# A change to a kernel

A Trainium2 kernel in raw Bass. Each change is traced through the code before it is run; then its result is given, and at the end why.

## The inputs

From the reference program:

~~~python
D_MODEL = 1024
BATCH = 1
SEQ = 256
DEPTH = 1
D_MIX = D_MODEL
GLA_HEADS = 4
GLA_DV = (D_MIX // 2) // GLA_HEADS
GLA_DK = GLA_DV // 2
GLA_LOWRANK = 16
GLA_TAU = 16.0
GLA_CHUNK = 16
ATT_HEADS = 8
ATT_HD = (D_MIX - GLA_HEADS * GLA_DV) // ATT_HEADS
DILATIONS = ((128, 1), (512, 4), (2048, 16))
ATT_BLOCK = 128
N_GROUPS = 4
EXPERTS_PER_GROUP = 8
N_EXPERTS = N_GROUPS * EXPERTS_PER_GROUP
TOP_K = 2
D_FF_EXPERT = 512
MOE_BLOCK = 128
EPS = 1e-6
GLA_QK = GLA_HEADS * GLA_DK
GLA_V = GLA_HEADS * GLA_DV
ATT_W = ATT_HEADS * ATT_HD
IN_SIZES = (GLA_QK, GLA_QK, GLA_V, GLA_V, GLA_LOWRANK, ATT_W, ATT_W, ATT_W)
IN_SPLITS = tuple(sum(IN_SIZES[:i + 1]) for i in range(len(IN_SIZES) - 1))
IN_COLS = sum(IN_SIZES)
CTX_LEN = 256
GRID_W = 64
CHUNK = 64
HG_DK = 128
HG_HEADS = D_MODEL // HG_DK
HG_DV = D_MODEL // HG_HEADS
HG_FDIM = HG_HEADS * HG_DK
HG_VDIM = HG_HEADS * HG_DV
ML_HEADS = 4
ML_DV = D_MODEL // ML_HEADS
ML_DK = ML_DV // 2
ML_QKDIM = ML_HEADS * ML_DK
def setup_inputs(seed=0):
    out = dict(first_inputs(seed))
    for name, value in second_inputs(seed + 1).items():
        if name != "x":
            out[name + "_2"] = value
    return out
def setup_inputs(seed=0):
    import zlib
    import numpy as np
    out = dict(_drawn_inputs(seed))
    spreads = {}
    factors = {'router_group_b': 6.566,
     'router_expert_b': 3.429,
     'ctx_2': 2.771,
     'b_ada_2': 2.693,
     'norm1_g_2': 8.0,
     'norm2_g_2': 11.787,
     'hg_lb_logits_2': 6.852,
     'hg_norm_g_2': 8.0,
     'ml_conv_b_2': 64.0,
     'ml_norm_g_2': 44.694,
     'b_group_2': 20.003,
     'b_router_2': 46.504,
     'final_norm_g_2': 7.995,
     'ml_conv_w_2': 6.702}
    for name, (base, spread) in spreads.items():
        noise = np.random.default_rng([zlib.crc32(name.encode()), seed]).standard_normal(out[name].shape)
        drawn = base * np.exp(spread * noise) if base else spread * noise
        out[name] = jnp.asarray(drawn.astype(out[name].dtype))
    for name, factor in factors.items():
        out[name] = (out[name] * factor).astype(out[name].dtype)
    return out
~~~

## The kernel

This version passes the check below. Parts that the changes do not touch are left out, as marked.

~~~python
from contextlib import ExitStack, contextmanager
import concourse.bass as bass
from concourse import mybir
ALU = mybir.AluOpType
ACT = mybir.ActivationFunctionType
AX_X = mybir.AxisListType.X
F32 = mybir.dt.float32
I32 = mybir.dt.int32
U8 = mybir.dt.uint8
P = 128
D = 1024
T = 256
TT = T // P
KD = D // P
EPS = 1e-6
BANK = 512
LEVELS = (1, 2, 4, 8, 16, 32, 64)
GH, GDK, GDV, GLR = 4, 64, 128, 16
AH, AHD = 8, 64
HH, HDK, HDV = 8, 128, 128
MH, MDK, MDV = 4, 128, 256
GRID_W = 64
CONV_W = 5
NE, NG, EPG = 32, 4, 8
# ... lines 25 to 30 left out
        self.sem, self.n = sem, 0
# ... lines 32 to 38 left out
def phase(nc, tag):
    sems = []
    with ExitStack() as st:
        def sb(name, shape, dt=F32):
            return st.enter_context(nc.sbuf_tensor(tag + name, shape, dt))
        def sem(name):
            sems.append(nc.alloc_semaphore(tag + name))
            return sems[-1]
# ... lines 47 to 49 left out
def setup(nc, stack):
    c = Core()
    c.nc = nc
    def sb(name, shape, dt=F32):
        return stack.enter_context(nc.sbuf_tensor(name, shape, dt))
    c.ring = sb("weight_ring", [P, 6, KD * FF])
    c.h = sb("residual", [P, TT, D])
    c.ident = sb("ident", [P, P])
    c.ones = sb("ones", [P, P])
    c.neg_half = sb("neg_half", [P, 16])
# ... lines 60 to 62 left out
    c.hsq = sb("residual_squares", [P, TT])
# ... lines 64 to 68 left out
    c.egain, c.eshift = (sb("expert_" + x, [P, 2, KD]) for x in ("gain", "shift"))
    c.ps = stack.enter_context(nc.psum_tensor("ps", [P, 8, BANK], F32))
# ... lines 71 to 73 left out
    def arrivals(tag, n):
        return [stack.enter_context(nc.semaphore(f"{tag}{i}")) for i in range(n)]
    c.s_e1, c.s_e2 = arrivals("experts_1_in", 7), arrivals("experts_2_in", 10)
    c.s_m2 = arrivals("mixer_2_in", 4)
    c.s_small = stack.enter_context(nc.semaphore("small_in"))
    c.s_gain = stack.enter_context(nc.semaphore("expert_gain_in"))
    c.rowb = sb("router_bias_row", [P, 2 * NE])
    c.lbl = sb("hg_bounds", [P, 2, 2, HH])
    c.states = sb("ctx_states", [P, 2 * D + 2 * MH * (MDV + 1)])
    c.S = c.states[:, 0:2 * D].rearrange("p (d n) -> p d n", d=2)
    c.C = c.states[:, 2 * D:].rearrange("p (d a n) -> p d a n", d=2, a=MH)
    c.s_lg = stack.enter_context(nc.semaphore("logits_done"))
    c.s_ctx_x = stack.enter_context(nc.semaphore("ctx_x_in"))
    c.s_ctx_w = arrivals("ctx_w_in", 2)
    return c
SMALL, GAIN = 16 * 21, 16 * 2
# ... lines 90 to 116 left out
def load_one(c, sp, sems, u, which, W, e=None, third=None):
# ... lines 118 to 120 left out
        src = W[2][0, e].rearrange("o (p k) f -> p o (k f)", k=KF)
    else:
        src = W[which][0, e].rearrange("o (p k) f -> p o (k f)", k=KD)
# ... lines 124 to 130 left out
def row_view(ap, a, b, parts=P):
    return ap[0:1, a:b].to_broadcast([parts, b - a])
PT_GROUPS = [(it, jt, half) for it in range(TT) for jt in range(it + 1) for half in range(2)]
def mixer1(c, t, mod):
    nc, ps, h = c.nc, c.ps, c.h
    with phase(nc, "m1_") as (st, sb, sem):
        NLV = len(LEVELS) + 1
        NP_ = 2 * D // BANK
        n = sb("n", [P, TT, D])
        nT = sb("nT", [P, KD, T])
        sq = sb("sq", [P, D])
        gcol = sb("gcol", [P, KD])
        stat = sb("stat", [P, 2, 16])
# ... lines 144 to 148 left out
        home, at = {}, 0
# ... lines 150 to 156 left out
        gv = sb("gv", [P, TT, 512])
# ... lines 158 to 161 left out
        M = sb("M", [P, 2, 2, T])
        AT = sb("AT", [P, GH, 4, P])
        cnt, add = (home[x].rearrange("p (t n) -> p t n", t=TT) for x in ("cnt", "add"))
# ... lines 165 to 170 left out
        catG, catA = nT[:, 0:4], nT[:, 4:8]
# ... lines 172 to 174 left out
        pick = sb("mod_pick", [P, 32])
# ... lines 176 to 181 stand in the diff
        Mf = M[:].rearrange("p x c n -> p (x c n)")
        dist, part = Mf[:, 0:T].bitcast(I32), Mf[:, T:2 * T].bitcast(I32)
        junk = Dl[:].rearrange("p x c n -> p (x c n)")
        s_x, s_gain, s_lrw, s_gn = [sem(f"x_in{i}") for i in range(TT)], sem("gain_in"), sem("lowrank_in"), sem("gla_gain_in")
# ... lines 186 to 188 left out
        s_sq, s_stat, s_rstd, s_n = sem("squares"), sem("stat"), sem("rstd"), sem("normed")
        s_tr, s_nTa, s_nTd = sem("transposed"), sem("nT_even"), sem("nT_odd")
# ... lines 191 to 193 left out
        s_A, s_Atk = sem("A_done"), sem("A_taken")
        s_og, s_ostat, s_orstd = sem("o_gla_done"), sem("o_stat"), sem("o_rstd")
        s_S, s_Stk, s_sub, s_exp, s_P = (sem(x) for x in ("S_done", "S_taken", "S_shifted", "S_exp", "P_ready"))
        s_PT, s_PTe, s_pv, s_pvtk = (sem(x) for x in ("PT_done", "PT_ready", "pv_done", "pv_taken"))
# ... lines 198 to 203 stand in the diff
               [("N", 4, 0), ("N", 4, 1), ("N", 5, 0), ("N", 5, 1)]
# ... lines 205 to 253 left out
        def _(pool):
# ... lines 255 to 264 left out
            pool.wait_ge(s_stat, 1)
            pool.wait_ge(s_zero, 1)
            pool.tensor_tensor(stat[:, 1, 0:TT], stat[:, 0, 0:TT], c.neg_half[:, 0:TT], ALU.pow).then_inc(s_rstd, 1)
            for tt in range(TT):
                pool.iota((dist, part)[tt], [[-1, T]], base=tt * P, channel_multiplier=1).then_inc(s_dist, 1)
# ... lines 270 to 282 stand in the diff
            pe.wait_ge(s_n, 2)
            for b in range(4):
# ... lines 285 to 287 left out
                last.then_inc(s_tr, 1)
            def project(j, ks=range(KD)):
                kind, x, i = jobs[j]
                bank = 4 + j % 2
# ... lines 292 to 334 left out
            def weighted_values():
                pe.wait_ge(s_PTe, len(PT_GROUPS))
                pe.wait_ge(s_evac, NJ)
                for hh in range(4):
                    for it in range(TT):
                        for jt in range(it + 1):
                            for par in range(2):
                                a = 2 * hh + par
                                p = PT1[:, a, :] if jt else PT0[:, a, it * P:(it + 1) * P]
                                at = (hh % 2) * T + it * P
# ... lines 345 to 383 left out
            def mod_total():
                pe.wait_ge(s_mptk, 1)
                for q in range(4):
                    last = pe.matmul(ps[:, 6, q * KD:(q + 1) * KD], mpart[:, q * P:(q + 1) * P], pick[:, 0:KD],
                                     start=False, stop=(q == 3), skip_group_check=True)
                last.then_inc(s_msum, 1)
            def merge(tt, half, ks):
                for k in ks:
# ... lines 392 to 397 stand in the diff
# ... lines 398 to 446 left out
            for tt in range(TT):
                pe.wait_ge(s_cat, tt + 1)
                for k in range(4):
                    last = pe.transpose(ps[:, 2 + tt, k * P:(k + 1) * P], n[:, tt, k * P:(k + 1) * P], c.ident[:])
                last.then_inc(s_ctr, 1)
            for tt in range(TT):
# ... lines 453 to 458 stand in the diff
            nonc = dict(allow_slow_non_contiguous=True)
            act.dma_start(gcol[:], t["norm1_g"].rearrange("o (k p) -> p (o k)", p=P), **nonc).then_inc(s_gain, 16)
# ... lines 461 to 465 left out
            act.wait_ge(s_x[1], 16)
            act.activation(junk, h[:, 1, :], ACT.Square, accum_out=stat[:, 0, 1:2]).then_inc(s_sq, 1)
            act.wait_ge(s_rstd, 1)
# ... lines 469 to 475 left out
            def take(j):
                kind, x, i = jobs[j]
                bank = 4 + j % 2
                act.wait_ge(s_proj, j + 1)
                if kind == "T":
                    dst = (aqT, akT)[x][:, i, :] if x < 2 else (qT, kT)[i // 2][:, i % 2, :]
                    scale = GDK ** -0.5 if x == 2 and i < 2 else 1.0
# ... lines 483 to 525 left out
            act.activation(mpart[:], ps[:, 7, :], ACT.Copy).then_inc(s_mptk, 1)
# ... lines 527 to 531 left out
            level(6)
# ... lines 533 to 538 stand in the diff
            act.wait_ge(s_msum, 1)
            for r in range(2):
                ins = act.activation(c.modc[:, r, :].rearrange("p (i q) -> p q i", q=4),
                                     ps[:, 6, 0:4 * KD].rearrange("p (q i r) -> p q i r", q=4, r=2)[:, :, :, r], ACT.Copy)
            ins.then_inc(s_modc, 1)
# ... lines 544 to 549 stand in the diff
            dve.memset(w_lr[:], 0.0).then_inc(s_lrz, 1)
            dve.memset(w_gate[:], 0.0).then_inc(s_lrz, 1)
            dve.memset(mcs[:], 0.0).then_inc(s_mz, 1)
            dve.wait_ge(s_x[0], 16)
            dve.tensor_tensor_reduce(sq[:], h[:, 0, :], h[:, 0, :], 1.0, 0.0, ALU.mult, ALU.add, stat[:, 0, 0:1]).then_inc(s_sq, 1)
            dve.wait_ge(s_sq, 2)
            dve.tensor_scalar(stat[:, 0, 0:TT], stat[:, 0, 0:TT], 1.0 / D, EPS, ALU.mult, ALU.add).then_inc(s_stat, 1)
            dve.wait_ge(s_rstd, 1)
            dve.tensor_scalar(n[:, 0, :], h[:, 0, :], stat[:, 1, 0:1], None, ALU.mult).then_inc(s_n, 1)
# ... lines 559 to 667 left out
            dve.tensor_scalar(stat[:, 0, 0:8], stat[:, 0, 0:8], 1.0 / GDV, EPS, ALU.mult, ALU.add).then_inc(s_ostat, 1)
            dve.wait_ge(s_orstd, 1)
            dve.wait_ge(s_gn, 16)
            for i2 in range(TT):
                o = n[:, i2, 0:512].rearrange("p (a n) -> p a n", a=4)
# ... lines 673 to 683 stand in the diff
    ps = c.ps
# ... lines 685 to 710 left out
    half = c.ctx_w
    brow = sb("ctx_bias_row", [1, 2, 256])
    big = c.ctx_big
    xc = big[:].rearrange("p (t d) -> p t d", t=TT)
# ... lines 715 to 720 left out
    wideF = wide[:].rearrange("p a n -> p (a n)")
    XW = T + 2
    Xc = wideF[:, 0:2 * XW + 2]
    Fb = wideF[:, 0:2 * XW].rearrange("p (x n) -> p x n", x=2)
    Kc = sq[:, 0:512].rearrange("p (x n) -> p x n", x=2)
# ... lines 726 to 732 stand in the diff
    mend = sb("ctx_mend", [MH, 2, 1])
    nmend = sb("ctx_nmend", [MH, 2, 1])
# ... lines 735 to 743 stand in the diff
    s_pad, s_cv, s_sg, s_kc, s_kd = (sem("ctx_" + a) for a in ("padded", "conv", "conv_sig", "keys", "hg_keys"))
# ... lines 745 to 755 left out
    def pool_start(pool):
        pool.wait_ge(c.s_small, SMALL)
# ... lines 758 to 779 stand in the diff
                mm = pe.transpose(ps[:, b, q * P:(q + 1) * P], xc[:, tt, k * P:(k + 1) * P], c.ident[:])
            mm.then_inc(s_xt, 1)
    def act_rows(act):
        act.wait_ge(s_gm, 2)
        for b in range(4):
            act.wait_ge(s_xt, b + 1)
            for k in (2 * b, 2 * b + 1):
                ins = act.activation(nT[:, k, :], ps[:, b, (k % 2) * T:(k % 2 + 1) * T], ACT.Identity,
                                     scale=mcol[:, 0, k:k + 1], bias=c.modc[:, 1, k:k + 1])
            ins.then_inc(s_n, 1)
# ... lines 790 to 813 left out
    def pe_early(pe, i):
        for what, g in early[i]:
            kind, a = groups[g]
            if what == "gate_cols":
                pe.wait_ge(s_ex, 2)
                o = pe_bank(pe, what, g, 6)
                for tile in range(TT):
                    for d in range(2):
                        at = (tile * 2 + d) * MH
# ... lines 823 to 926 left out
        link = lambda ins: c.vch(dve, ins)
        link(dve.memset(Vm[:, :, MDV:VW], 1.0))
        dve.memset(Xc, 0.0).then_inc(s_pad, 1)
    def dve_step(dve, i):
        link = lambda ins: c.vch(dve, ins)
# ... lines 932 to 976 left out
        if i in at_step and groups[at_step[i]][0] in ("mk", "hf"):
# ... lines 978 to 991 left out
            else:
# ... lines 993 to 996 left out
                for j in range(2):
# ... lines 998 to 1000 left out
                    link(dve.tensor_tensor_scan(fs, fs, c.ones[:, 0:1].to_broadcast([P, T]), 1.0, ALU.mult, ALU.mult))
                    beside = Fb[:, j, 2:T + 2] if d == 0 else Fb[:, j, 0:T]
                    ins = dve.scalar_tensor_tensor(K[:, j, :], K[:, j, :], c.oml[:, d, h1:h1 + 1], beside, ALU.mult, ALU.mult)
# ... lines 1004 to 1010 stand in the diff
def moe(c, t, w, last):
    nc, ps, h = c.nc, c.ps, c.h
    with phase(nc, w["tag"]) as (st, sb, sem):
        NR = NG + NE
        STATIC = NE - 2
        SETS = w["sets"]
        TURNS = STATIC // SETS
        mod, ready = w.get("mod"), w.get("ready")
        gain, shift = c.egain, c.eshift
        if mod is not None:
            gate_m = sb("gate_m", [P, 256])
# ... lines 1022 to 1028 stand in the diff
            sq = sb("sq", [P, D])
# ... lines 1030 to 1042 stand in the diff
        ibx = sb("iota_b", [1, MAXBLK - NE])
# ... lines 1044 to 1051 left out
        both = sb("both", [P, TT, NE])
# ... lines 1053 to 1076 left out
        xT = sb("xT", [P, KD, SLOTS])
# ... lines 1078 to 1084 stand in the diff
        s_first, s_uph, s_tot = [sem(f"first_half_in{j}") for j in range(2)], sem("half_up_done"), sem("totals_done")
        s_sq, s_stat, s_rstd, s_n = sem("squares"), sem("stat"), sem("rstd"), sem("normed")
# ... lines 1087 to 1094 stand in the diff
        downs = [c.ring[:, 2, :], c.ring[:, 5, :]] + ([third[:, 2, :]] if SETS == 3 else []) + [c.states[:, 0:KD * FF]]
        ONCE = SETS == 2
        DOWNS = len(downs) - ONCE
        LEAD = DOWNS - SETS
# ... lines 1099 to 1106 left out
        s_g, s_gT, s_Gt, s_xT, s_Gw = (sem(x) for x in ("g_ready", "gT_ready", "Gt_ready", "xT_ready", "Gw_ready"))
# ... lines 1108 to 1113 left out
        def count(eng):
            eng.wait_ge(s_table, 1)
            return eng.value_load(npair_i[0:1, 0:1], min_val=1, max_val=(MAXBLK - STATIC) // 2)
# ... lines 1117 to 1125 stand in the diff
                             W[2][0, e].rearrange("o (p k) f -> p o (k f)", k=KF)).then_inc(s_w2[down_at(i)], 16)
            def load_expert(i):
                u, e, done = i % SETS, bass.ds(i, 1), i - SETS + 1
                if done == 1:
                    for half in range(2):
                        sp.wait_ge((s_uph, s_up)[half], 1)
                        cs = slice(half * KD * FF // 2, (half + 1) * KD * FF // 2)
                        for which in range(2):
                            sp.dma_start(c.ring[:, which, cs].rearrange("p (o n) -> p o n", o=1),
                                         W[which][0, e].rearrange("o (p k) f -> p o (k f)", k=KD)[:, :, cs]).then_inc((s_first, sems)[half][which], 16)
# ... lines 1136 to 1145 left out
            if mod is not None:
                for m in range(4):
                    at = 5 * D + m * 256
# ... lines 1149 to 1182 left out
                m2_load(c, sp, t, 2)
# ... lines 1184 to 1194 stand in the diff
# ... lines 1195 to 1197 left out
            if x is not None:
                x.pool_start(pool)
            if last:
                pool.wait_ge(s_stat, 1)
                pool.tensor_tensor(stat[:, 1, 0:TT], stat[:, 0, 0:TT], c.neg_half[:, 0:TT], ALU.pow).then_inc(s_rstd, 1)
# ... lines 1203 to 1206 left out
            link(pool.tensor_scalar(stat[:, 1, 2:4], c.rowb[:, 0:TT], EPS, None, ALU.mult))
            pool.wait_ge(s_out, 2)
            link(pool.tensor_scalar(stat[:, 0, 2:4], stat[:, 0, 2:4], 1.0 / D, None, ALU.mult))
            link(pool.tensor_tensor(stat[:, 1, 2:4], stat[:, 1, 2:4], stat[:, 0, 2:4], ALU.add))
# ... lines 1211 to 1235 stand in the diff
                              start=True, stop=False, skip_group_check=True)
                mm.then_inc(s_comb, 1)
            if x is not None:
# ... lines 1239 to 1333 left out
# ... lines 1334 to 1360 stand in the diff
                x.act_rows(act)
            act.wait_ge(s_vd, 1)
            act.activation(gate[:, 1, :], gate[:, 0, :], ACT.Exp).then_inc(s_ve, 1)
            gated = ACT.Silu if x is None else ACT.Sigmoid
            act.activation(act_g[:], c.ones[:], gated).then_inc(s_y, 1)
            def expert(i):
                known = isinstance(i, int)
                act.wait_ge(s_up, i + 1)
                act.wait_ge(s_g, i + 1)
# ... lines 1370 to 1395 left out
            else:
                for x2 in range(2):
                    if x2:
                        act.wait_ge(s_end, 2)
                    for tt in range(TT):
                        at = 4 * tt + 2 * x2
                        act.activation(nT[:, at:at + 2, :], acc(tt, 2 - 2 * x2, 4 - 2 * x2), ACT.Square,
                                       accum_out=part[:, tt, x2:x2 + 1]).then_inc(s_sum, 1)
                act.wait_ge(s_end, 4)
                act.activation(n[:, 1, :], h[:, 1, :], ACT.Square, accum_out=stat[:, 0, 3:4]).then_inc(s_out, 1)
# ... lines 1406 to 1428 stand in the diff
                dve.transpose(xg[:], ps[:, 5, 0:256].rearrange("p (s k) -> p k s", k=KD)).then_inc(s_xg, 1)
                dve.wait_ge(s_xg, j + 1)
                if mod is None:
                    dve.tensor_tensor(xT[:], xg[:], by_k(gain), ALU.mult).then_inc(s_xT, 1)
                else:
# ... lines 1434 to 1455 stand in the diff
# ... lines 1456 to 1462 left out
            dve.tensor_tensor(gtmp[:], gl[:], wide_of(gm, NG), ALU.subtract).then_inc(s_gd, 1)
# ... lines 1464 to 1587 left out
            if not last:
                dve.wait_ge(s_frow, 16)
                for m in range(4):
# ... lines 1591 to 1593 left out
                    dve.tensor_tensor(h[:, :, cs], ps[:, m, :].rearrange("p (t n) -> p t n", t=TT),
                                      frow[:, None, cs].to_broadcast([P, TT, 256]), ALU.mult).then_inc(s_end, 1)
                dve.wait_ge(s_end, 4)
                dve.tensor_tensor_reduce(sq[:], h[:, 0, :], h[:, 0, :], 1.0, 0.0, ALU.mult, ALU.add, stat[:, 0, 2:3]).then_inc(s_out, 1)
                return
            for tt in range(TT):
                hv = sq[:, 512 * tt:512 * tt + 256]
                link(dve.tensor_copy(hv, ps[:, 3, tt * 256:(tt + 1) * 256]))
                dve.tensor_tensor_reduce(sq[:, 512 * tt + 256:512 * tt + 512], hv, hv, 1.0, 0.0, ALU.mult, ALU.add, part[:, tt, 1:2]).then_inc(s_sum, 1)
# ... lines 1603 to 1609 stand in the diff
                dve.scalar_tensor_tensor(by_m(dst), acc(tt, 0, 4), stat[:, 1, tt:tt + 1], by_m(frow[:]), ALU.mult, ALU.mult).then_inc(s_end, 1)
# ... lines 1611 to 1624 left out
def mixer2(c, t, mod):
    nc, ps, h = c.nc, c.ps, c.h
    with phase(nc, "m2_") as (st, sb, sem):
        NLV = len(LEVELS) + 1
# ... lines 1629 to 1632 left out
        S, C, mctx, lb, oml = c.S, c.C, c.mctx, c.lb, c.oml
        by_k = lambda v: v.rearrange("p (k n) -> p k n", k=KD)
        nT, nTp = by_k(c.three[:, 2, 0:KD * T]), by_k(c.three[:, 2, KD * T:])
# ... lines 1636 to 1645 left out
        AT = s5.rearrange("p (a q n) -> p a q n", a=HH, q=4)
# ... lines 1647 to 1680 left out
        RW = 2 * NE
        hT, spare = nT, nTp[:].rearrange("p k n -> p (k n)")
        rw = spare[:, 0:KD * RW].rearrange("p (k e) -> p k e", k=KD)
        parts, halves, rb = spare[:, 512:512 + T], spare[:, 768:768 + RW], spare[:, 832:832 + RW]
        shw = spare[:, 896:896 + KD * P].rearrange("p (k n) -> p k n", k=KD)
        junk = S[:].rearrange("p d n -> p (d n)")
        mcol, bT = c.gain2, c.bias2
        stat = sb("stat", [P, 2, 16])
# ... lines 1689 to 1702 left out
        s_gm, s_n, s_n1, s_hsc, s_tr, s_nTa, s_nTd, s_nTp = (sem(a) for a in (
            "gain", "normed0", "normed1", "h_scaled", "n_tr", "nT_even", "nT_odd", "nT_permuted"))
        s_lbd, s_q, s_qtk, s_p, s_ptk, s_e, s_f, s_kd = (sem(a) for a in (
            "biases_negated", "q_done", "q_taken", "gate_done", "gate_taken", "sigmoid", "gates_scaled", "diag_keys"))
        s_t, s_ttk, s_M, s_A, s_Atk, s_iM, s_o = (sem(a) for a in ("tok_done", "tok_taken", "scaled", "A_done", "A_taken", "inter", "o_done"))
# ... lines 1708 to 1710 left out
        s_pad, s_g, s_raw, s_mv, s_rows, s_az, s_ln, s_max, s_ex, s_cols, s_ctk = (sem("ml_" + a) for a in (
            "padded", "gates", "raw", "moved", "rows_in", "az", "ln", "max", "exps", "cols", "cols_taken"))
        s_x, s_xtk, s_cv, s_qk, s_v, s_vtk, s_gate = (sem("ml_" + a) for a in ("qk", "qk_taken", "conv", "qk_silu", "tok", "tok_taken", "gate"))
# ... lines 1714 to 1717 left out
        s_rw, s_rpad, s_shw, s_shp, s_rb, s_rwg = (sem("router_" + a) for a in ("in", "padded", "shift_wide", "shift_done", "bias_in", "scaled"))
        s_h, s_hT, s_hca, s_hcd, s_part, s_pc, s_rowb, s_hsq, s_hrs = (sem("head_" + a) for a in (
            "h", "hT", "hT_even", "hT_odd", "parts", "parts_taken", "bias", "squares", "rstd"))
# ... lines 1721 to 2088 left out
            def h_transposes(g, ks, bank):
                tile = g % 2
                for q, k in enumerate(ks):
                    mm = pe.transpose(ps[:, bank, q * P:(q + 1) * P], h[:, tile, k * P:(k + 1) * P], c.ident[:])
                mm.then_inc(s_hT, 1)
            def router(ks, tokens):
                for k in ks:
                    j = k % 2
                    mm = pe.matmul(ps[RW * j:RW * j + RW, 4, tokens], rw[:, k, :], hT[:, k, tokens], start=(k < 2), stop=(k >= KD - 2),
                                   skip_group_check=True)
                return mm
# ... lines 2100 to 2241 left out
            def squares(g):
                half, tile = divmod(g, 2)
                at = 2 * tile + half
                act.activation(junk[:, g * 512:g * 512 + 512], h[:, tile, half * 512:half * 512 + 512], ACT.Square,
                               accum_out=stat[:, 0, at:at + 1]).then_inc(s_hsq, 1)
# ... lines 2247 to 2560 left out
EXPERTS_1 = dict(tag="e1_", g="norm2_g", gw="router_group_w", gb="router_group_b", ew="router_expert_w",
                 eb="router_expert_b", w1="expert_w1", w3="expert_w3", w2="expert_w2", fg="final_norm_g")
EXPERTS_2 = dict(tag="e2_", g="norm2_g_2", gw="w_group_2", gb="b_group_2", ew="w_router_2",
                 eb="b_router_2", w1="w_gate_2", w3="w_up_2", w2="w_down_2", fg="final_norm_g_2")
def two_blocks(nc, t, mod):
    with ExitStack() as stack:
        c = setup(nc, stack)
        with ExitStack() as st:
            c.mctx = st.enter_context(nc.sbuf_tensor("ctx_m", [MH, 2, 1], F32))
            c.lb, c.oml = (st.enter_context(nc.sbuf_tensor(n, [P, 2, HH], F32)) for n in ("hg_low", "hg_span"))
            with ExitStack() as early:
                c.early = early.enter_context(nc.sbuf_tensor("ctx_early", [P, 2 * D + 2 * KD * 256], F32))
# ... lines 2573 to 2582 stand in the diff
        'hg_lb_logits_2', 'hg_norm_g_2', 'ml_conv_w_2', 'ml_conv_b_2', 'ml_norm_g_2', 'w_branch_a_2',
        'w_branch_b_2', 'w_out_2', 'w_group_2', 'b_group_2', 'w_router_2', 'b_router_2', 'w_gate_2', 'w_up_2',
        'w_down_2', 'final_norm_g_2']
def kernel(**inputs):
# ... lines 2587 to 2597 left out
    mod = nc.dram_tensor("modulation_rows", (2, 6 * 1024), _mybir.dt.from_np(_np.dtype("float32"))).ap()
# ... lines 2599 to 2601 left out
~~~

## The check

Each version is built for the chip and then run in the instruction-level simulator with its race detector on. The run must end, and the outputs must be finite and agree with the reference within bounds. A version can fail by a data race, a semaphore race, a deadlock, NaN or inf, wrong values, a read of memory that it has not written, or a refusal by the build. The simulator fills memory that was never written with NaN and refuses most reads of bytes that still belong to an earlier tile.

## Change 1, to the kernel above

~~~diff
--- before.py
+++ after.py
@@ -176,6 +176,15 @@
         brow = sb("mod_bias_rows", [2 * KD, P])
         each = sb("mod_each", [2 * KD, 4, 4, 2])
         mask_f = sb("mask_f", [P, 7, P], U8)
+        RW = 2 * NE
+        hT = AT[:].rearrange("p h q n -> p (h q n)").rearrange("p (k n) -> p k n", k=KD)
+        spare = M[:].rearrange("p x c n -> p (x c n)")
+        rw = spare[:, 0:KD * RW].rearrange("p (k e) -> p k e", k=KD)
+        parts, halves = spare[:, 512:512 + T], spare[:, 768:768 + RW]
+        hjunk = (gv[:].rearrange("p t n -> p (t n)"), sq)
+        xc = c.ctx_big.rearrange("p (t d) -> p t d", t=TT)
+        cjunk = n[:, :, 512:1024]
+        hstat = sb("head_stat", [P, 2, 8])
         flat = lambda x: x[:].rearrange("p a n -> p (a n)")
         col, row, xor = (flat(az)[:, i * P:(i + 1) * P].bitcast(I32) for i in range(3))
         gt, high = (flat(zT)[:, i * P:(i + 1) * P].bitcast(I32) for i in range(2))
@@ -198,6 +207,10 @@
         s_cat, s_ctr, s_cT, s_mix = (sem(x) for x in ("cat_ready", "cat_transposed", "catT_ready", "mix_done"))
         s_mc, s_mz, s_mcs, s_pick, s_mb = (sem("mod_" + x) for x in ("c_in", "zeroed", "silu", "pick", "bias_in"))
         s_mpart, s_mptk, s_msum, s_modc = (sem("mod_" + x) for x in ("part", "part_taken", "sum", "cols"))
+        s_rw, s_rpad, s_rwg = sem("router_in"), sem("router_padded"), sem("router_scaled")
+        s_h, s_hT, s_hca, s_hcd, s_part, s_pc, s_hsq, s_hrs = (sem("head_" + a) for a in (
+            "h", "hT", "hT_scalar", "hT_vector", "parts", "parts_taken", "squares", "rstd"))
+        s_csq, s_crs, s_cxn = sem("ctx_squares"), sem("ctx_rstd"), sem("ctx_normed")
         w_cols = [1552, 2064, 0, 1024, 512, 2576]
         jobs = [("T", 0, i) for i in range(4)] + [("T", 1, i) for i in range(4)] + [("T", 2, i) for i in range(4)] + \
                [("lr", None, 0), ("N", 3, 0), ("z", None, 0), ("z", None, 1), ("N", 3, 1)] + \
@@ -270,13 +283,34 @@
             pool.dma_start(brow[:], t["b_ada_2"][:, 0:2 * D].rearrange("o (k p) -> (o k) p", p=P)).then_inc(s_mb, 16)
             pool.dma_start(gn[:], row_view(t["gla_norm_g"], 0, GDV)).then_inc(s_gn, 16)
             pool.memset(AT[:], 0.0).then_inc(s_AT0, 1)
+            link(pool.memset(c.rowb[:], 0.0))
             link(pool.memset(c.wg[:], 0.0))
             link(pool.memset(c.bg[:], 0.0))
             pool.wait_ge(s_proj, 9)
             both_ways(pool, c.egain, t["norm2_g"], c.s_gain)
             load_small(c, pool, t)
+            pool.wait_ge(s_A, NLV + 1)
+            pool.memset(rw[:, :, NG:NE], 0.0).then_inc(s_rpad, 1)
+            pool.tensor_tensor(halves, c.ident[:, 0:RW], c.ident[:, RW:P], ALU.add).then_inc(s_rpad, 1)
+            pool.dma_start(rw[:, :, NE:RW], t["router_expert_w"][0].rearrange("(k p) e -> p k e", p=P)).then_inc(s_rw, 16)
+            pool.dma_start(rw[:, :, 0:NG], t["router_group_w"][0].rearrange("(k p) e -> p k e", p=P)).then_inc(s_rw, 16)
             pool.wait_ge(s_ostat, 1)
             pool.tensor_tensor(stat[:, 1, 0:8], stat[:, 0, 0:8], c.neg_half[:, 0:8], ALU.pow).then_inc(s_orstd, 1)
+            pool.wait_ge(s_csq, 2)
+            pool.tensor_scalar(hstat[:, 1, 4:6], hstat[:, 0, 4:6], 1.0 / D, EPS, ALU.mult, ALU.add).then_inc(s_crs, 1)
+            pool.wait_ge(s_crs, 1)
+            pool.tensor_tensor(hstat[:, 1, 6:8], hstat[:, 1, 4:6], c.neg_half[:, 0:TT], ALU.pow).then_inc(s_crs, 1)
+            pool.wait_ge(s_rw, 32)
+            pool.wait_ge(s_rpad, 2)
+            pool.wait_ge(c.s_gain, GAIN)
+            pool.tensor_tensor(rw, rw, c.egain[:, 0, :][:, :, None].to_broadcast([P, KD, RW]), ALU.mult).then_inc(s_rwg, 1)
+            pool.wait_ge(s_hsq, 4)
+            pool.tensor_tensor(hstat[:, 1, 0:TT], hstat[:, 0, 0:4:2], hstat[:, 0, 1:4:2], ALU.add).then_inc(s_hrs, 1)
+            pool.wait_ge(s_hrs, 1)
+            pool.tensor_scalar(hstat[:, 1, 2:4], hstat[:, 1, 0:TT], 1.0 / D, EPS, ALU.mult, ALU.add).then_inc(s_hrs, 1)
+            pool.wait_ge(s_hrs, 2)
+            pool.tensor_tensor(c.hsq[:], hstat[:, 1, 2:4], c.neg_half[:, 0:TT], ALU.pow).then_inc(s_hrs, 1)
+            pool.wait_ge(s_hrs, 3)
         @block.tensor
         def _(pe):
             pe.wait_ge(s_ident, 1)
@@ -392,6 +426,31 @@
                     last = pe.matmul(ps[:, 4 + 2 * half + tt, :], nT[:, k, tt * P:(tt + 1) * P], piece(c, slots[WO + half])[:, k, :],
                                      start=(k == 4), stop=(k == 3))
                 return last
+            def h_transposes(g):
+                tile, half = divmod(g, 2)
+                for x in range(2):
+                    pe.wait_ge(s_h, g + 1 + (x if g == 3 else 0))
+                    for q in (2 * x, 2 * x + 1):
+                        k = 4 * half + q
+                        mm = pe.transpose(ps[:, g, q * P:(q + 1) * P], h[:, tile, k * P:(k + 1) * P], c.ident[:])
+                    if x or g == 3:
+                        mm.then_inc(s_hT, 1)
+            def router(ks, tile):
+                tokens = slice(tile * P, (tile + 1) * P)
+                for k in ks:
+                    if tile == 0 and k == 0:
+                        pe.wait_ge(s_rwg, 1)
+                        pe.wait_ge(s_hca, 2)
+                    elif tile and k == 0:
+                        pe.wait_ge(s_hca, 3)
+                    elif tile and k == 4:
+                        pe.wait_ge(s_hca, 4)
+                    elif tile and k == 6:
+                        pe.wait_ge(s_hcd, 1)
+                    j = k % 2
+                    mm = pe.matmul(ps[RW * j:RW * j + RW, 4, tokens], rw[:, k, :], hT[:, k, tokens], start=(k < 2), stop=(k >= KD - 2),
+                                   skip_group_check=True)
+                return mm
             early, late = range(0, 4), range(4, KD)
             for j in range(9):
                 project(j)
@@ -453,6 +512,17 @@
                 pe.wait_ge(s_cT, tt + 1)
                 for half in range(2):
                     merge(tt, half, range(4)).then_inc(s_mix, 1)
+                    if tt or half:
+                        h_transposes(2 * tt + half - 1)
+                    if tt and half:
+                        router(range(KD), 0)
+            router(range(4), 1)
+            h_transposes(3)
+            router(range(4, KD), 1).then_inc(s_part, 1)
+            pe.wait_ge(s_pc, 1)
+            for tile in range(TT):
+                mm = pe.matmul(ps[:, 5, tile * RW:(tile + 1) * RW], parts[:, tile * P:(tile + 1) * P], halves, start=True, stop=True)
+            mm.then_inc(c.s_lg, 1)
         @block.scalar
         def _(act):
             link = lambda ins: c.ach(act, ins)
@@ -533,6 +603,13 @@
             level(7)
             take(20)
             level(8)
+            act.wait_ge(c.s_ctx_x, 16)
+            act.wait_ge(s_PT, len(PT_GROUPS))
+            for tt in range(TT):
+                act.activation(cjunk, xc[:, tt, :].rearrange("p (x n) -> p x n", x=2), ACT.Square,
+                               accum_out=hstat[:, 0, 4 + tt:5 + tt]).then_inc(s_csq, 1)
+                if tt == 0:
+                    act.wait_ge(s_csq, 1)
             for b in range(2):
                 act.wait_ge(s_pv, b + 1)
                 act.activation(catA[:, 2 * b:2 * b + 2, :].rearrange("p k n -> p (k n)"), ps[:, 4 + b, :], ACT.Copy).then_inc(s_pvtk, 1)
@@ -544,6 +621,28 @@
             for tt in range(TT):
                 act.wait_ge(s_ctr, tt + 1)
                 act.activation(catG[:, :, tt * P:(tt + 1) * P], ps[:, 2 + tt, :].rearrange("p (k n) -> p k n", k=4), ACT.Copy).then_inc(s_cT, 1)
+            act.wait_ge(s_crs, 2)
+            for tt in range(TT):
+                act.activation(xc[:, tt, :], xc[:, tt, :], ACT.Copy, scale=hstat[:, 1, 6 + tt:7 + tt]).then_inc(s_cxn, 1)
+            def squares(g):
+                tile, half = divmod(g, 2)
+                act.wait_ge(s_h, g + 1 + (g == 3))
+                act.activation(hjunk[tile][:, half * 512:half * 512 + 512], h[:, tile, half * 512:half * 512 + 512], ACT.Square,
+                               accum_out=hstat[:, 0, g:g + 1]).then_inc(s_hsq, 1)
+            def take_hT(g):
+                tile, half = divmod(g, 2)
+                act.wait_ge(s_hT, g + 1)
+                ks = 4 if g < 3 else 2
+                act.activation(hT[:, 4 * half:4 * half + ks, tile * P:(tile + 1) * P], ps[:, g, 0:ks * P].rearrange("p (k n) -> p k n", k=ks),
+                               ACT.Copy).then_inc(s_hca, 1)
+            squares(0)
+            squares(1)
+            take_hT(0)
+            squares(2)
+            take_hT(1)
+            take_hT(2)
+            squares(3)
+            take_hT(3)
         @block.vector
         def _(dve):
             link = lambda ins: c.vch(dve, ins)
@@ -673,11 +772,17 @@
                 link(dve.tensor_tensor(o, o, stat[:, 1, i2 * 4:i2 * 4 + 4][:, :, None].to_broadcast([P, 4, P]), ALU.mult))
                 link(dve.tensor_tensor(o, o, gn[:, None, :].to_broadcast([P, 4, P]), ALU.mult))
                 dve.tensor_tensor(n[:, i2, 0:512], n[:, i2, 0:512], gr[:, i2, :], ALU.mult).then_inc(s_cat, 1)
-            for tt in range(TT):
-                for half in range(2):
-                    dve.wait_ge(s_mix, 2 * tt + half + 1)
-                    link(dve.tensor_tensor(h[:, tt, half * 512:half * 512 + 512], h[:, tt, half * 512:half * 512 + 512],
-                                           ps[:, 4 + 2 * half + tt, :], ALU.add))
+            for g in range(4):
+                tt, half = divmod(g, 2)
+                dve.wait_ge(s_mix, g + 1)
+                for x in range(2 if g == 3 else 1):
+                    a, w = half * 512 + 256 * x, 512 if g < 3 else 256
+                    dve.tensor_tensor(h[:, tt, a:a + w], h[:, tt, a:a + w], ps[:, 4 + 2 * half + tt, 256 * x:256 * x + w], ALU.add).then_inc(s_h, 1)
+            dve.wait_ge(s_hT, 5)
+            dve.tensor_copy(hT[:, 6:8, P:T], ps[:, 3, 2 * P:4 * P].rearrange("p (k n) -> p k n", k=2)).then_inc(s_hcd, 1)
+            dve.wait_ge(s_part, 1)
+            dve.tensor_copy(parts, ps[:, 4, 0:T]).then_inc(s_pc, 1)
+            dve.wait_ge(s_h, 5)
 O_HQ, O_HF, O_HV, O_HG = 0, 1024, 3072, 4096
 O_MQ, O_MV, O_MI, O_MG, O_P11, O_P12 = 5120, 6144, 7168, 7184, 8208, 9232
 def context(c, t, sb, sem, nT, sq, wide):
@@ -726,7 +831,6 @@
     K = Kc
     sg = sq[:, 512:1024].rearrange("p (x n) -> p x n", x=2)
     kdT = sq[:, 512:1024].rearrange("p (x t n) -> p x t n", x=2, t=TT)
-    stat = sb("ctx_stat", [P, 2, TT])
     mcol = sb("ctx_mod", [P, 2, KD])
     wg, bg = c.wg, c.bg
     bk, cw, cb = c.bM[:, MH:], c.cw[:, :, MH:], c.cb[:, MH:]
@@ -735,9 +839,8 @@
     gcols = sb("ctx_gcols", [P, TT, 2, MH])
     lbl = c.lbl
     lbm, nbF = sb("ctx_lbm", [P, 2, HH]), sb("ctx_nbF", [P, 2, HH])
-    s_x = c.s_ctx_x
     s_w, s_row = c.s_ctx_w, [sem(f"ctx_row_in{i}") for i in range(2)]
-    s_sq, s_rs, s_gm, s_xn = sem("ctx_squares"), sem("ctx_rstd"), sem("ctx_gain"), sem("ctx_normed")
+    s_gm = sem("ctx_gain")
     s_xt, s_n, s_raw, s_g, s_mv, s_rows = (sem("ctx_" + a) for a in ("x_tr", "nT", "raw", "gates", "moved", "rows_in"))
     s_az, s_ln, s_mend, s_ex = (sem("ctx_" + a) for a in ("az", "ln", "mend", "row_exp"))
     s_fill, s_take = {b: sem(f"ctx_bank{b}_filled") for b in (6, 7)}, {b: sem(f"ctx_bank{b}_taken") for b in (6, 7)}
@@ -758,22 +861,7 @@
         pool.tensor_scalar(mcol[:, 1, :], c.modc[:, 1, KD:2 * KD], 1.0, None, ALU.add).then_inc(s_gm, 1)
         pool.wait_ge(s_gm, 1)
         pool.tensor_tensor(mcol[:, 0, :], c.gain2[:, 0, :], mcol[:, 1, :], ALU.mult).then_inc(s_gm, 1)
-        pool.wait_ge(s_sq, 2)
-        pool.tensor_scalar(stat[:, 0, :], stat[:, 0, :], 1.0 / D, EPS, ALU.mult, ALU.add).then_inc(s_rs, 1)
-        pool.wait_ge(s_rs, 1)
-        pool.tensor_tensor(stat[:, 1, :], stat[:, 0, :], c.neg_half[:, 0:TT], ALU.pow).then_inc(s_rs, 1)
-    def act_squares(act):
-        act.wait_ge(s_x, 16)
-        for tt in range(TT):
-            act.activation(wideF, xc[:, tt, :], ACT.Square, accum_out=stat[:, 0, tt:tt + 1]).then_inc(s_sq, 1)
-            if tt == 0:
-                act.wait_ge(s_sq, 1)
-    def act_scale(act):
-        act.wait_ge(s_rs, 2)
-        for tt in range(TT):
-            act.activation(xc[:, tt, :], xc[:, tt, :], ACT.Copy, scale=stat[:, 1, tt:tt + 1]).then_inc(s_xn, 1)
     def pe_transposes(pe):
-        pe.wait_ge(s_xn, 2)
         for b in range(4):
             for q in range(4):
                 k, tt = 2 * b + q // 2, q % 2
@@ -1004,7 +1092,7 @@
                 ins.then_inc(s_kd, 1)
     x.sp_step, x.pool_start = sp_step, pool_start
     x.pe_taken, x.act_gates = pe_taken, act_gates
-    x.act_squares, x.act_scale, x.act_rows, x.act_early, x.act_main = act_squares, act_scale, act_rows, act_early, act_main
+    x.act_rows, x.act_early, x.act_main = act_rows, act_early, act_main
     x.pe_transposes, x.pe_gates, x.pe_moves, x.pe_early, x.pe_main = pe_transposes, pe_gates, pe_moves, pe_early, pe_main
     x.dve_start, x.dve_step = dve_start, dve_step
     return x
@@ -1022,7 +1110,7 @@
         frow = sb("final_row", [P, D])
         n = sb("n", [P, TT, D])
         third = c.three if SETS == 3 else None
-        if ready:
+        if SETS == 3:
             nT, sq = third[:, 1, 0:KD * T].rearrange("p (k n) -> p k n", k=KD), third[:, 0, 0:D]
         else:
             nT = sb("nT", [P, KD, T])
@@ -1030,13 +1118,8 @@
         stat = sb("stat", [P, 2, 4])
         part = sb("stat_part", [P, TT, 2])
         RW = 2 * NE
-        if ready:
-            lg = sb("logits", [P, 2, TT, NE])
-            gl, el = lg[:, 0, :, 0:NG], lg[:, 1]
-        else:
-            rw = sb("rw", [P, KD, RW])
-            gl = sb("group_logits", [P, TT, NG])
-            el = sb("expert_logits", [P, TT, NE])
+        lg = sb("logits", [P, 2, TT, NE])
+        gl, el = lg[:, 0, :, 0:NG], lg[:, 1]
         tri = sb("tri", [P, P])
         ie = sb("iota_e", [P, NE])
         ip_i = sb("iota_p_i", [P, 1], I32)
@@ -1078,7 +1161,6 @@
         act_g = sb("act_g", [P, P])
         g = sb("g", [P, KF, 32])
         gT = sb("gT", [P, KF, 32])
-        halves = gT[:, 0:2, :].rearrange("p a n -> p (a n)")
         y = sb("y", [P, 256])
         x = context(c, t, sb, sem, nT, sq, wide) if "context" in w else None
         s_router, s_frow, s_gm = sem("router_in"), sem("final_row_in"), sem("gate_in")
@@ -1087,8 +1169,7 @@
         s_tr, s_nTa, s_nTd, s_lg, s_lgtk = sem("tr"), sem("nT_even"), sem("nT_odd"), sem("lg_done"), sem("lg_taken")
         s_gd, s_ge, s_vd, s_ve, s_iota, s_ie = (sem(x) for x in ("gdiff", "gexp", "vdiff", "vexp", "iota", "iota_experts"))
         s_hot, s_pos, s_slot, s_rows, s_rtk = (sem(x) for x in ("hot", "pos_done", "slots", "rows_done", "rows_taken"))
-        parts = sq[:, 0:T]
-        s_table, s_pad, s_part, s_ptk = sem("block_table"), sem("router_padded"), sem("logit_parts"), sem("parts_taken")
+        s_table = sem("block_table")
         sems = w["sems"]
         s_w1, s_w3, s_w2 = sems[0:3 * SETS:3], sems[1:3 * SETS:3], sems[2:3 * SETS:3] + sems[3 * SETS:]
         s_half = [sem(f"second_half_in{j}") for j in range(4)]
@@ -1117,9 +1198,6 @@
         block = st.enter_context(nc.Block())
         @block.sync
         def _(sp):
-            if not ready:
-                sp.dma_start(rw[:, :, NE:RW], t[w["ew"]][0].rearrange("(k p) e -> p k e", p=P)).then_inc(s_router, 16)
-                sp.dma_start(rw[:, :, 0:NG], t[w["gw"]][0].rearrange("(k p) e -> p k e", p=P)).then_inc(s_router, 16)
             def load_down(i):
                 e = bass.ds(i, 1)
                 sp.dma_start(downs[down_at(i)].rearrange("p (o n) -> p o n", o=1),
@@ -1184,11 +1262,6 @@
         @block.gpsimd
         def _(pool):
             link = lambda ins: c.pch(pool, ins)
-            if not ready:
-                pool.memset(rw[:, :, NG:NE], 0.0).then_inc(s_pad, 1)
-                pool.tensor_tensor(halves, c.ident[:, 0:RW], c.ident[:, RW:P], ALU.add).then_inc(s_pad, 1)
-                pool.wait_ge(s_stat, 1)
-                pool.tensor_tensor(stat[:, 1, 0:TT], stat[:, 0, 0:TT], c.neg_half[:, 0:TT], ALU.pow).then_inc(s_rstd, 1)
             pool.iota(ie[:], [[1, NE]], base=0, channel_multiplier=0, allow_small_or_imprecise_dtypes=True).then_inc(s_ie, 1)
             link(pool.iota(ibx[:], [[1, MAXBLK - NE]], base=0, channel_multiplier=0, allow_small_or_imprecise_dtypes=True))
             link(pool.iota(ip_i[:], [[0, 1]], base=0, channel_multiplier=1))
@@ -1211,25 +1284,6 @@
             link(pool.tensor_tensor(c.hsq[:], stat[:, 1, 2:4], c.neg_half[:, 0:TT], ALU.pow))
         @block.tensor
         def _(pe):
-            if not ready:
-                pe.wait_ge(s_n, 2)
-                for b in range(4):
-                    for q in range(4):
-                        k, tt = 2 * b + q // 2, q % 2
-                        mm = pe.transpose(ps[:, b, q * P:(q + 1) * P], n[:, tt, k * P:(k + 1) * P], c.ident[:])
-                    mm.then_inc(s_tr, 1)
-                pe.wait_ge(s_router, 32)
-                pe.wait_ge(s_pad, 2)
-                for k in range(KD):
-                    if k % 2 == 0:
-                        pe.wait_ge((s_nTa, s_nTd)[(k // 2) % 2], k // 4 + 1)
-                    j = k % 2
-                    mm = pe.matmul(ps[RW * j:RW * j + RW, 4, 0:T], rw[:, k, :], nT[:, k, :], start=(k < 2), stop=(k >= KD - 2))
-                mm.then_inc(s_part, 1)
-                pe.wait_ge(s_g, 1)
-                for tt in range(TT):
-                    mm = pe.matmul(ps[:, 5, tt * RW:(tt + 1) * RW], parts[:, tt * P:(tt + 1) * P], halves, start=True, stop=True)
-                mm.then_inc(s_lg, 1)
             def residual():
                 for m in range(4):
                     mm = pe.matmul(ps[:, m, :].rearrange("p (t n) -> p t n", t=TT), c.ident[:], h[:, :, m * 256:(m + 1) * 256],
@@ -1334,27 +1388,8 @@
             combine()
         @block.scalar
         def _(act):
-            if ready:
-                for tt in range(TT):
-                    act.activation(n[:, tt, :], h[:, tt, :], ACT.Copy, scale=c.hsq[:, tt:tt + 1]).then_inc(s_n, 1)
-            else:
-                junk = nT[:, 0:4].rearrange("p k n -> p (k n)")
-                act.activation(junk, h[:, 1, :], ACT.Square, accum_out=stat[:, 0, 1:2]).then_inc(s_sq, 1)
-                act.wait_ge(s_rstd, 1)
-                act.activation(n[:, 1, :], h[:, 1, :], ACT.Copy, scale=stat[:, 1, 1:2]).then_inc(s_n, 1)
-                act.wait_ge(c.s_gain, w["gains"])
-                for b in (0, 2):
-                    act.wait_ge(s_tr, b + 1)
-                    for k in (2 * b, 2 * b + 1):
-                        src = ps[:, b, (k % 2) * T:(k % 2 + 1) * T]
-                        if mod is None:
-                            ins = act.activation(nT[:, k, :], src, ACT.Copy, scale=gain[:, 0, k:k + 1])
-                        else:
-                            ins = act.activation(nT[:, k, :], src, ACT.Identity, scale=gain[:, 0, k:k + 1], bias=shift[:, 0, k:k + 1])
-                    ins.then_inc(s_nTa, 1)
-            if x is not None:
-                x.act_squares(act)
-                x.act_scale(act)
+            for tt in range(TT):
+                act.activation(n[:, tt, :], h[:, tt, :], ACT.Copy, scale=c.hsq[:, tt:tt + 1]).then_inc(s_n, 1)
             act.wait_ge(s_gd, 1)
             act.activation(gtmp[:], gtmp[:], ACT.Exp).then_inc(s_ge, 1)
             if x is not None:
@@ -1406,23 +1441,6 @@
         @block.vector
         def _(dve):
             link = lambda ins: c.vch(dve, ins)
-            if not ready:
-                dve.tensor_tensor_reduce(sq[:], h[:, 0, :], h[:, 0, :], 1.0, 0.0, ALU.mult, ALU.add, stat[:, 0, 0:1]).then_inc(s_sq, 1)
-                dve.wait_ge(s_sq, 2)
-                dve.tensor_scalar(stat[:, 0, 0:TT], stat[:, 0, 0:TT], 1.0 / D, EPS, ALU.mult, ALU.add).then_inc(s_stat, 1)
-                dve.wait_ge(s_rstd, 1)
-                dve.tensor_scalar(n[:, 0, :], h[:, 0, :], stat[:, 1, 0:1], None, ALU.mult).then_inc(s_n, 1)
-                dve.wait_ge(c.s_gain, w["gains"])
-                for b in (1, 3):
-                    dve.wait_ge(s_tr, b + 1)
-                    for k in (2 * b, 2 * b + 1):
-                        src = ps[:, b, (k % 2) * T:(k % 2 + 1) * T]
-                        if mod is None:
-                            ins = dve.tensor_scalar(nT[:, k, :], src, gain[:, 0, k:k + 1], None, ALU.mult)
-                        else:
-                            ins = dve.tensor_scalar(nT[:, k, :], src, gain[:, 0, k:k + 1], shift[:, 0, k:k + 1], ALU.mult, ALU.add)
-                    ins.then_inc(s_nTd, 1)
-                dve.wait_ge(c.s_small, SMALL)
             by_k = lambda v: v[:, 1, :, None].to_broadcast([P, KD, SLOTS])
             def take_x(j):
                 dve.wait_ge(s_gather, j + 1)
@@ -1434,22 +1452,15 @@
                     dve.tensor_tensor(xT[:], xg[:], by_k(gain), ALU.mult).then_inc(s_xm, 1)
                     dve.wait_ge(s_xm, j + 1)
                     dve.tensor_tensor(xT[:], xT[:], by_k(shift), ALU.add).then_inc(s_xT, 1)
-            if ready:
-                dve.wait_ge(c.s_lg, ready)
-                two = lambda v: v.rearrange("p (x e) -> p x e", x=2)
-                for tt in range(TT):
-                    dve.scalar_tensor_tensor(lg[:, :, tt, :], two(ps[:, 5, tt * RW:(tt + 1) * RW]), c.hsq[:, tt:tt + 1], two(c.rowb[:]),
-                                             ALU.mult, ALU.add).then_inc((s_g, s_lgtk)[tt], 1)
-                dve.wait_ge(s_lgtk, 1)
-                dve.wait_ge(s_g, 1)
-            else:
-                dve.wait_ge(s_part, 1)
-                dve.tensor_copy(parts, ps[:, 4, 0:T]).then_inc(s_g, 1)
-                dve.wait_ge(s_lg, 1)
-                logits = ps[:, 5, 0:TT * RW].rearrange("p (t n) -> p t n", t=TT)
-                dve.tensor_tensor(gl[:], logits[:, :, 0:NG], c.rowb[:, None, 0:NG].to_broadcast([P, TT, NG]), ALU.add).then_inc(s_lgtk, 1)
-                dve.tensor_tensor(el[:], logits[:, :, NE:RW], c.rowb[:, None, NE:RW].to_broadcast([P, TT, NE]), ALU.add).then_inc(s_lgtk, 1)
-                dve.wait_ge(s_lgtk, 2)
+            dve.wait_ge(c.s_lg, ready)
+            dve.wait_ge(c.s_small, SMALL)
+            dve.wait_ge(c.s_gain, w["gains"])
+            two = lambda v: v.rearrange("p (x e) -> p x e", x=2)
+            for tt in range(TT):
+                dve.scalar_tensor_tensor(lg[:, :, tt, :], two(ps[:, 5, tt * RW:(tt + 1) * RW]), c.hsq[:, tt:tt + 1], two(c.rowb[:]),
+                                         ALU.mult, ALU.add).then_inc((s_g, s_lgtk)[tt], 1)
+            dve.wait_ge(s_lgtk, 1)
+            dve.wait_ge(s_g, 1)
             dve.wait_ge(s_ie, 1)
             wide_of = lambda x, m: x[:, :, None].to_broadcast([P, TT, m])
             row_of = lambda x, m: x[:, None, 0:m].to_broadcast([P, TT, m])
@@ -1603,7 +1614,7 @@
             dve.wait_ge(s_sum, 4)
             link(dve.tensor_reduce(stat[:, 0, 0:TT], part[:], AX_X, ALU.add))
             dve.tensor_scalar(stat[:, 0, 0:TT], stat[:, 0, 0:TT], 1.0 / D, EPS, ALU.mult, ALU.add).then_inc(s_stat, 1)
-            dve.wait_ge(s_rstd, 1 if ready else 2)
+            dve.wait_ge(s_rstd, 1)
             dve.wait_ge(s_frow, 16)
             for tt in range(TT):
                 dst = n[:, tt, :]
@@ -2573,10 +2584,10 @@
                 c.ctx_big = c.early[:, 0:2 * D]
                 c.ctx_w = c.early[:, 2 * D:].rearrange("p (u n) -> p u n", u=2)
                 mixer1(c, t, mod)
-                moe(c, t, dict(EXPERTS_1, sets=2, gains=GAIN, sems=c.s_e1, context=True), False)
+                moe(c, t, dict(EXPERTS_1, sets=2, gains=GAIN, sems=c.s_e1, ready=1, context=True), False)
             c.three = st.enter_context(nc.sbuf_tensor("expert_set_2", [P, 3, KD * FF], F32))
             mixer2(c, t, mod)
-            moe(c, t, dict(EXPERTS_2, sets=3, gains=3 * GAIN, mod=mod[0:1, :], sems=c.s_e2, ready=1), True)
+            moe(c, t, dict(EXPERTS_2, sets=3, gains=3 * GAIN, mod=mod[0:1, :], sems=c.s_e2, ready=2), True)
 _INS = ['x', 'norm1_g', 'w_in', 'gla_gate_w2', 'gla_gate_b', 'gla_norm_g', 'w_out', 'norm2_g', 'router_group_w',
         'router_group_b', 'router_expert_w', 'router_expert_b', 'expert_w1', 'expert_w3', 'expert_w2',
         'final_norm_g', 'c_2', 'ctx_2', 'c_ctx_2', 'w_ada_2', 'b_ada_2', 'norm1_g_2', 'norm2_g_2', 'w_in_2', 'b_in_2',
~~~

### Trace

1. Hunks in order.
 - mixer1 buffers: `hT` is a view of AT, `rw/parts/halves` are views of M, `hjunk` is gv/sq, `cjunk` is `n[:, :, 512:1024]`, and `hstat` is new at 64 bytes.
 - mixer1 semaphores: 14 are added (router_*, head_*, ctx_*).
 - pool: zeroes `c.rowb`, fills and scales `rw`, and computes the ctx and residual rstd.
 - PE: `h_transposes` into banks 0-3, `router` into bank 4, folded logits into bank 5, `c.s_lg` +1.
 - act: ctx squares and scaling, `squares`, `take_hT`.
 - DVE: residual adds count `s_h` to 5, then half of bank 3 and `parts` are copied.
 - context: stat, squares and scale are removed.
 - moe: the not-ready path is removed, and `ready` becomes 1 and 2.

2. Shapes. AT holds 4*4*128 = 2048 floats, equal to KD*T. M holds 2*2*256 = 1024: rw takes 0:512, parts 512:768, halves 768:832. `cjunk` is [P,2,512] and its input is rearranged to [P,2,512]. gv flat is 1024 columns. All fit. In moe, `lg` replaces the larger `rw` for e1, so space does not grow there.

3. Who owns M when pool writes `rw`? Pool runs `pool.wait_ge(s_A, NLV + 1)`, which is 9, and act shows levels up to `level(8)`, so nine levels agree with nine. The PE increments of s_A are left out. Columns NG:NE come from the memset, 0:NG and NE:RW from two DMAs. Pool waits `s_rw` 32, `s_rpad` 2 and `c.s_gain` GAIN before scaling. PE waits `s_rwg` before its first router matmul. Covered.

4. ctx rows. Act waits `c.s_ctx_x` 16; the issuing DMA is left out, though `c.early` already spans mixer1. Act also waits for all six PT groups, and its next wait is `s_pv`, which PE raises only after `s_PTe` 6, so the new wait adds no cycle. Squares 0 and 1 share no bytes of `cjunk`, and `s_csq` 1 separates them anyway. Pool waits `s_csq` 2 and raises `s_crs` to 2; act then scales `xc`. Nobody waits on `s_cxn`. Is e1's transpose of `xc` ordered? ScalarE is strict FIFO, the later `take_hT(3)` raises `s_hca` to 4, and PE waits for that before its last router matmuls. The same PE queue reads `xc` in e1. No fault appears here.

5. Residual adds against merges. Merge banks in order are 4, 6, 5, 7, raising `s_mix` 1..4. DVE g=0..3 reads `4 + 2 * half + tt`, also 4, 6, 5, 7. `s_h` becomes 1, 2, 3, then 4 and 5 for the two 256-column pieces of g=3. PE calls `h_transposes(0)` after mix 2, (1) after mix 3, (2) after mix 4, each waiting `s_h` g+1. Banks 2 and 3 were emptied under `s_cT` 1 and 2, already waited. Router tile 0 enters bank 4 after `s_h` 3, past DVE's read of it.

6. Deadlock test. Router tile 0 waits `s_hca` 2: act runs squares(0), squares(1), take(0), squares(2), take(1), needing `s_h` 3 and `s_hT` 2, both raised already. Router tile 1, k=0, waits `s_hca` 3: take(2) needs `s_hT` 3, raised. `h_transposes(3)` waits `s_h` 4 and 5, which depend only on DVE adds. k=4 waits `s_hca` 4 and k=6 waits `s_hcd` 1. No cycle.

7. Bank 3 in that last group. PE runs, for x=0, k=4,5 into columns 0:256 and, because `if x or g == 3`, raises `s_hT` to 4. For x=1 it waits `s_h` 5, writes k=6,7 into columns 256:512 and raises `s_hT` to 5. Act runs `act.wait_ge(s_hT, g + 1)`, which is 4, and reads `ps[:, 3, 0:256]`. Is the PE write of columns 256:512 finished by then? Act's earlier `squares(3)` waits `s_h` 5, the same value PE needs to start that write. Both engines are released together and act never waits for `s_hT` 5. The bytes are disjoint, but bank and quadrants are the same and nothing orders the two.

8. Second pair in bank 3. DVE waits `s_hT` 5 and reads `ps[:, 3, 2 * P:4 * P]`. Act's take(3) reads `ps[:, 3, 0:256]` and DVE does not wait `s_hca` 4. After `s_h` 5, act spends roughly 186 + 427 ns on a 512-column square before take(3), while PE does two transposes and DVE a 256-column PSUM read. The windows of DVE and act can coincide. The Trainium skill's PSUM page says two different engines on one bank × quadrant collide even on disjoint columns, reads with reads included. This is a bank conflict that the code leaves open.

9. Does the passing code avoid this? Act in e1 reads `acc(tt, 2, 4)` first and waits `s_end` 2 before `acc(tt, 0, 2)`, while DVE walks m=0 upwards. The old code gave act banks 0 and 2 and DVE banks 1 and 3. Those places split work by whole banks, whereas the new code splits inside one bank.

10. Accumulation. Router tile 1 starts with `start=(k < 2)` in bank 4 and clears written bits of tile 0's columns, but tile 0's sums are complete and data stays. Its own start matmuls write rows 0:64 and 64:128, different quadrants. `parts` copies all 128 rows after `s_part`, and bank 5 was last read at `s_h` 3. Fold output is raised through `c.s_lg`.

11. Residual statistics. g = 2*tile + half; `0:4:2` plus `1:4:2` sums both halves per tile. Pool waits `s_hsq` 4 and orders each stage through `s_hrs` up to 3. `c.hsq` is written before e1 reads it. Scaling `rw` by gain column 0 matches the former nT scaling, and the factor hsq applied to the logits restores the norm.

12. e1 counts. `s_n` was 1+1 and is now 2 from act. `s_g` was 1 and is now 1, so `act.wait_ge(s_g, i + 1)` keeps its base. `s_lgtk` ends at 1 instead of 2; other waits on it in unseen lines cannot be judged. `c.rowb` columns 4:32 are zeroed through link before `load_small`, so the whole row is finite. `c.s_lg` becomes 1 then 2, matching the `ready` values if mixer2 still adds one. e2 now waits `c.s_gain` 96; the increments are left out.

13. Weighing. Arithmetic, buffer ownership and deadlock tests close on the printed lines. The open fault is bank 3: PE write against act read, then act read against DVE read, with no semaphore between. It bites if the detector works by bank rather than by byte. The forecast is a data race by PSUM bank conflict, with a pass the main alternative.

Verdict before the run: it fails with a data race (chance of passing: 49 in 100).

### Result

The version failed with a data race.

~~~text
PsumBankConflict: PSUM bank conflict (core 0): Activation READ(ps) and the earlier PE WRITE(ps) both use PSUM bank 3, partitions 0-31, and nothing orders them: the earlier instruction is PE instruction #419 and engine Activation is only synchronized with PE instructions through #417.
Prior Instruction I-673 :  PE Matmult out=[dt.float32@ps_set+1920:[[4096, 128], [1, 128]]] in=[dt.float32@ident_set:[[128, 128], [1, 128]], dt.float32@residual_set+1920:[[2048, 128], [1, 128]]] start_tensor_calc=True stop_tensor_calc=True is_transpose=True tile_size=(128, 128) tile_position=(0, 0)  update:S[m1_head_hT]++1
Current Instruction I-829 : ACT Activation wait:S[m1_head_hT]>=4 out=[dt.float32@m1_AT_set+1152:[[2048, 128], [256, 2], [1, 128]]] in=[dt.float32@ps_set+1536:[[4096, 128], [1, 256]], 0, 1, 0] func=ActivationFunctionType.Copy  update:S[m1_head_hT_scalar]++1
~~~

## Trying a fix

Step 7 found it: I-673 is the k=7 transpose (ps offset 1920, bank 3), PE #419; I-829 is `take_hT(3)`, synchronized only through #417 by `m1_head_hT>=4`. Moving the last pair to bank 6, retired at `s_h` 2, also separates step 8's DVE read.

~~~diff
--- before.py
+++ after.py
@@ -433,5 +433,5 @@
                     for q in (2 * x, 2 * x + 1):
                         k = 4 * half + q
-                        mm = pe.transpose(ps[:, g, q * P:(q + 1) * P], h[:, tile, k * P:(k + 1) * P], c.ident[:])
+                        mm = pe.transpose(ps[:, 6 if g == 3 and x else g, q * P:(q + 1) * P], h[:, tile, k * P:(k + 1) * P], c.ident[:])
                     if x or g == 3:
                         mm.then_inc(s_hT, 1)
@@ -780,5 +780,5 @@
                     dve.tensor_tensor(h[:, tt, a:a + w], h[:, tt, a:a + w], ps[:, 4 + 2 * half + tt, 256 * x:256 * x + w], ALU.add).then_inc(s_h, 1)
             dve.wait_ge(s_hT, 5)
-            dve.tensor_copy(hT[:, 6:8, P:T], ps[:, 3, 2 * P:4 * P].rearrange("p (k n) -> p k n", k=2)).then_inc(s_hcd, 1)
+            dve.tensor_copy(hT[:, 6:8, P:T], ps[:, 6, 2 * P:4 * P].rearrange("p (k n) -> p k n", k=2)).then_inc(s_hcd, 1)
             dve.wait_ge(s_part, 1)
             dve.tensor_copy(parts, ps[:, 4, 0:T]).then_inc(s_pc, 1)
~~~

Act alone reads bank 3 after `s_hT` 4, while PE writes bank 6 and DVE reads it after `s_hT` 5. The PE write follows `s_h` 5, past DVE's g=1 read, and `s_hcd` 1 orders PE's later uses. No count or space changes. The remaining risk is a second fault in the expert phase, where left-out waits may depend on the old `s_lgtk` total of 2. A pass is more likely than not. Chance of passing: 77 in 100.

The patched version passed the check.

The run confirms that the patch cures the reported fault; it was not run on a chip. The change keeps its early start on k = 4, 5, and no wait is added. The pass also answers the forecast's worry about left-out waits on `s_lgtk`, which was a guess. Groups 0 to 2 raise `s_hT` only after their whole bank is written, so no other group of this `h_transposes` needs mending.

## Why change 1 failed

The deciding rule is from the Trainium skill's PSUM page: two engines' accesses to one bank × quadrant must be ordered, reads against reads included, even where the bytes are disjoint. Before the change, expert block 1 raised `s_tr` after all four transposes of a bank and gave each bank one reader. The page reports a hardware error and wrong data when such accesses overlap; whether these would overlap on a chip was not measured.

The trace in hindsight. Step 7 decided it and holds: the shared wait on `s_h` 5 orders nothing between the two engines. A clause of step 4 is false: it says that squares 0 and 1 share no bytes of `cjunk`, but both activations write the whole of `cjunk`. The `act.wait_ge(s_csq, 1)` between them orders the two writes. That wait, not `s_pv`, is also act's next one, but act's own square meets it, so step 4's finding of no fault stands. The result settles step 13's doubt whether the detector works by bank: it does, on disjoint columns. Step 8's second pair was not reported; the patched version lacks it, since DVE reads bank 6. Step 9 leaned on `acc`, whose definition is left out, step 3 on unprinted `s_A` increments, step 4 on unprinted `s_pv` increments, and step 12 on unprinted `c.s_gain` increments and mixer2's increment of `c.s_lg`. Step 13 therefore goes too far in saying that the ownership and deadlock tests close on the printed lines. The patched version leaves those parts alone.

To carry over. When a change splits the fill of one PSUM bank × quadrant so that a reader may start on the first half, check that the remaining writes and the other half's reader, if on another engine, are ordered with that read, or place the halves in different banks or different quadrants.
